# A change to a kernel

A Trainium2 kernel in Tile for eight cores. Each change is traced through the code before it is run; then its result is given, and at the end why.

## The inputs

From the reference program:

~~~python
D_MODEL = 1024
BATCH = 1
SEQ = 256
DEPTH = 2
N_MIXERS = 2
N_CONV_LAYERS = (DEPTH + 1) // 2
N_POOL_LAYERS = DEPTH // 2
CONV_WIDTH = 3
POOL_WINDOWS = (2, 4, 8, 16)
N_POOL_GROUPS = len(POOL_WINDOWS)
POOL_GROUP_W = D_MODEL // N_POOL_GROUPS
N_KEYS = 128
N_EXPERTS = N_KEYS * N_KEYS
PEER_HEADS = 8
PEER_TOPK = 16
D_QUERY = 256
D_HALF = D_QUERY // 2
TOK_CHUNK = 128
N_MOD = 6
EPS = 1e-6
kernel_name = "hybrid_shortconv_pool_peer_adaln"
_drawn_inputs = setup_float32
def setup_float32(seed: int = 0) -> dict:
    key = jax.random.key(0)
    ks = jax.random.split(key, 20)
    D = D_MODEL
    nrm = lambda k, shape, s: jax.random.normal(k, shape, jnp.float32) * s
    inv = D ** -0.5
    return {
        "x": nrm(ks[0], (BATCH, SEQ, D), 1.0),
        "c": nrm(ks[1], (BATCH, D), 1.0),
        "norm1_g": 1.0 + nrm(ks[2], (DEPTH, D), 0.05),
        "norm2_g": 1.0 + nrm(ks[3], (DEPTH, D), 0.05),
        "w_mod": nrm(ks[4], (DEPTH, D, N_MOD * D), 0.5 * inv),
        "b_mod": nrm(ks[5], (DEPTH, N_MOD * D), 0.02),
        "conv_w_in": nrm(ks[6], (N_CONV_LAYERS, D, 3 * D), inv),
        "conv_w": nrm(ks[7], (N_CONV_LAYERS, CONV_WIDTH, D), CONV_WIDTH ** -0.5),
        "conv_w_out": nrm(ks[8], (N_CONV_LAYERS, D, D), inv),
        "pool_w_in": nrm(ks[9], (N_POOL_LAYERS, D, D), inv),
        "pool_w_grp": nrm(ks[10], (N_POOL_LAYERS, N_POOL_GROUPS, POOL_GROUP_W, POOL_GROUP_W), POOL_GROUP_W ** -0.5),
        "pool_scale": 1.0 + nrm(ks[11], (N_POOL_LAYERS, D), 0.1),
        "pool_w_out": nrm(ks[12], (N_POOL_LAYERS, D, D), inv),
        "peer_w_q": nrm(ks[13], (DEPTH, D, PEER_HEADS * D_QUERY), inv),
        "peer_k1": nrm(ks[14], (DEPTH, N_KEYS, D_HALF), D_HALF ** -0.5),
        "peer_k2": nrm(ks[15], (DEPTH, N_KEYS, D_HALF), D_HALF ** -0.5),
        "peer_u": nrm(ks[16], (DEPTH, N_EXPERTS, D), inv),
        "peer_v": nrm(ks[17], (DEPTH, N_EXPERTS, D), 0.5),
        "final_g": 1.0 + nrm(ks[18], (D,), 0.05),
    }
def setup_float32(seed=0):
    import zlib
    import numpy as np
    out = dict(_drawn_inputs(seed))
    spreads = {}
    factors = {}
    for name, (base, spread) in spreads.items():
        noise = np.random.default_rng([zlib.crc32(name.encode()), seed]).standard_normal(out[name].shape)
        drawn = base * np.exp(spread * noise) if base else spread * noise
        out[name] = __import__('jax').numpy.asarray(drawn.astype(out[name].dtype))
    for name, factor in factors.items():
        out[name] = (out[name] * factor).astype(out[name].dtype)
    return out
def setup_inputs():
    return {k: jnp.asarray(v).astype(jnp.bfloat16) for k, v in setup_float32(0).items()}
~~~

## The kernel

This version passes the check below. Parts that the changes do not touch are left out, as marked.

~~~python
import contextlib
import numpy as np
import concourse.bass as bass
from concourse import mybir
BF = mybir.dt.bfloat16
F32 = mybir.dt.float32
I32 = mybir.dt.int32
ACT = mybir.ActivationFunctionType
OP = mybir.AluOpType
AX = mybir.AxisListType
ENG = mybir.EngineType
GROUPS = [list(range(8))]
# ... lines 13 to 19 stand in the diff
    return {
        "conv_w": (None, None, ALL),
        "conv_w_out": (None, None, ALL),
        "pool_w_in": (None, None, ALL),
        "pool_w_out": (None, None, ALL),
        "peer_w_q": (None, None, ALL),
        "peer_u": (None, ALL, None),
        "peer_v": (None, ALL, None),
    }
def kernel(tc, ins, outs):
    nc = tc.nc
    out = outs[0]
    pid = nc.sync.partition_id()
    cnt = np.zeros((8, 128, 260), np.float32)
    for r in range(8):
        g = r // 2
        cnt[r, :, 0:256] = 1.0 / np.minimum(np.arange(256) + 1, WINDOWS[g])
        for s in range(4):
            cnt[r, :, 256 + s] = 1.0 if s <= g else 0.0
    cnt_dram = nc.inline_tensor(cnt, name="pool_cnt")
    with contextlib.ExitStack() as es:
        W = es.enter_context(tc.sbuf_pool(name="w", bufs=1))
        PU = es.enter_context(tc.psum_pool(name="pu", bufs=2))
        PT = es.enter_context(tc.psum_pool(name="pt", bufs=2))
        PV = es.enter_context(tc.psum_pool(name="pv", bufs=2))
        PS = es.enter_context(tc.psum_pool(name="ps", bufs=2))
        es.enter_context(tc.manual_schedule())
        def T(shape, dt, name, tag=None, bufs=1):
            return W.tile(shape, dt, name=name, tag=tag or name, bufs=bufs)
        loads = []
        def dep(a, b):
            tc.add_manual_dep(a.ins, b.ins.name, mybir.DependencyInfo(mybir.DependencyClass.Sync, mybir.DependencyReason.DATA), reason="throttle")
        def load(dst, src, after=None):
            i = nc.sync.dma_start(out=dst, in_=src)
            if len(loads) >= IN_FLIGHT:
                dep(i, loads[-IN_FLIGHT])
            if after is not None:
                dep(i, after)
            loads.append(i)
            return i
        warm = T([128, 1], F32, "warm")
        nc.vector.memset(warm[:], 0.0)
        nc.scalar.activation(warm[:], warm[:], ACT.Gelu)
        rowa = T([104, 128], BF, "rowa")
        nc.scalar.dma_start(out=rowa[96:104, :], in_=ins["c"][:, :].rearrange("o (k p) -> (o k) p", p=128))
        nc.scalar.dma_start(out=rowa[0:96, :], in_=ins["b_mod"][:, :].rearrange("l (k p) -> (l k) p", p=128))
        xin = T([128, 2, 1024], BF, "xin", tag="grecv0")
        x_src = ins["x"][0, :, :].rearrange("(i p) d -> p i d", p=128)
        wm_src = [ins["w_mod"][l, :, :].rearrange("(k p) n -> p k n", p=128) for l in range(2)]
        wma = T([128, 8, 256], BF, "wma", tag="wp")
        load(xin[:, 0, :], x_src[:, 0, :])
        load(xin[:, 1, :], x_src[:, 1, :])
# ... lines 72 to 88 stand in the diff
        nc.gpsimd.iota(idx_n[:], pattern=[[0, 2], [1, 128]], base=0, channel_multiplier=0)
        idx_c = T([128, NCAND], I32, "idx_c")
        off = 0
        for lo, hi, n in BLOCKS:
            m = (hi - lo) * n
            nc.gpsimd.iota(idx_c[:, off:off + m].rearrange("p (a b) -> p a b", b=n), pattern=[[16, hi - lo], [1, n]], base=16 * lo, channel_multiplier=0)
# ... lines 95 to 100 stand in the diff
                inc = cc.remote_dma_broadcast_einops(every[:], mine[:], remote_sem=recv, repeat=pattern)
                cc.wait_inc(recv, inc, acquire=[every[:]])
        def alltoall(dst, src, pattern="R p S f -> S p R f"):
            with tc.collective(replica_groups=GROUPS, shared_outs=[dst[:]], sems=1) as cc:
# ... lines 105 to 122 stand in the diff
        nc.vector.tensor_copy(ca[:], pca[:])
        th = T([128, 8], F32, "th")
        nc.scalar.activation(th[:], ca[:, 96:104], ACT.Tanh, scale=0.5)
        nc.vector.tensor_scalar(th[:], th[:], 0.5, 0.5, op0=OP.mult, op1=OP.add)
        cact = T([128, 8], BF, "cact")
        nc.vector.tensor_tensor(cact[:], th[:], ca[:, 96:104], OP.mult)
        def gemv(wm, n, name):
            ps = PS.tile([128, n], F32, name="pmod", tag="s")
            for j in range(n):
# ... lines 132 to 162 stand in the diff
            src = ins["peer_w_q"][l, :, :].rearrange("(k p) n -> p k n", p=128)
            for k in range(0, 8, 4):
                load(wq[:, k:k + 4, :], src[:, k:k + 4, :])
            load(kin[:, 0, :], ins["peer_k1"][l, :, :])
            load(kin[:, 1, :], ins["peer_k2"][l, :, :])
            return wq, kin
        uT = [T([128, 16, 8, 128], BF, f"uT{l}") for l in range(2)]
# ... lines 170 to 176 stand in the diff
                vv[l] = T([128, 16, 1024], BF, f"vv{l}", tag="vv")
            load(vv[l][:, n, :], ins["peer_v"][l, n * 128:(n + 1) * 128, :])
        def flip(l, n, eng="act"):
            pt = PT.tile([128, 8, 128], BF, name="pt", tag="pt")
            for k in range(8):
                nc.tensor.transpose(pt[:, k, :], un[l][n][:, k * 128:(k + 1) * 128], ident[:])
            if eng == "act":
                nc.scalar.copy(uT[l][:, n], pt[:])
            else:
                nc.vector.tensor_copy(uT[l][:, n], pt[:])
        q0 = load_q(0)
        for n in range(6):
            load_u(0, n)
        for n in range(6, 16):
            load_u(0, n)
            load_v(0, n - 6)
        for n in range(10, 16):
            load_v(0, n)
        def scale_col(dst, m, g0):
            nc.vector.tensor_scalar(dst, m, 1.0, None, op0=OP.add)
            nc.vector.tensor_tensor(dst, dst, cb[:, g0:g0 + 8], OP.mult)
        pcb = PS.tile([128, 51], BF, name="pcb", tag="s")
        nc.tensor.transpose(pcb[:], rowb[:], ident[0:51, 0:51])
        cb = T([128, 51], F32, "cb")
        nc.vector.tensor_copy(cb[:], pcb[:])
        ma = T([128, 16], F32, "ma")
        nc.vector.tensor_tensor(ma[:], mod0a[:].rearrange("p r j -> p (r j)"), ca[:, 0:16], OP.add)
        A0 = T([128, 8], F32, "A0")
        scale_col(A0[:], ma[:, 8:16], 0)
        h0 = T([128, 8, 256], BF, "h0", tag="grecv1")
        for q in range(2):
            pt = PT.tile([128, 4, 256], BF, name="pt", tag="pt")
            for k in range(4):
                for i in range(2):
                    nc.tensor.transpose(pt[:, k, i * 128:(i + 1) * 128], xn[:, i, (4 * q + k) * 128:(4 * q + k + 1) * 128], ident[:])
            for k in range(4):
                kk = 4 * q + k
                if k % 2 == 0:
                    nc.vector.tensor_scalar(h0[:, kk, :], pt[:, k, :], A0[:, kk:kk + 1], ma[:, kk:kk + 1], op0=OP.mult, op1=OP.add)
                else:
# ... lines 217 to 223 stand in the diff
        nc.scalar.copy(cg[:], pcu[:, 0, :])
        v = T([128, 272], F32, "v", tag="f1")
        nc.vector.memset(v[:, 0:2], 0.0)
        nc.vector.tensor_tensor(v[:, 2:258], cg[:], pcu[:, 1, :], OP.mult)
        cv = T([128, 272], F32, "cv", tag="f2")
        nc.vector.tensor_scalar(cv[:, 0:256], v[:, 0:256], cb[:, 48:49], None, op0=OP.mult)
        nc.vector.scalar_tensor_tensor(cv[:, 0:256], v[:, 1:257], cb[:, 49:50], cv[:, 0:256], op0=OP.mult, op1=OP.add)
        nc.vector.scalar_tensor_tensor(cv[:, 0:256], v[:, 2:258], cb[:, 50:51], cv[:, 0:256], op0=OP.mult, op1=OP.add)
        gs = T([128, 256], BF, "gs")
        nc.vector.tensor_tensor(gs[:], cv[:, 0:256], pb[:], OP.mult)
        ga = T([128, 8, 256], BF, "ga", tag="gsend1")
        gather(ga, gs)
        px = PS.tile([128, 8, 32], BF, name="px", tag="s")
        for k in range(8):
# ... lines 238 to 244 stand in the diff
            n = x.shape[-1]
            tmp = T([128, 8, n], F32, "addg", tag=f"addg{n}")
            nc.vector.tensor_tensor(tmp[:], y, bc(gate, n), OP.mult)
            nc.vector.tensor_tensor(x, x, tmp[:], OP.add)
        def columns_out(w, a, gate, l, fill=None):
            py = PU.tile([128, 256], F32, name="py", tag="u")
            for k in range(8):
                nc.tensor.matmul(py[:], w[:, k, :], a[:, k, :], start=k == 0, stop=k == 7)
            ys = T([128, 8, 32], BF, f"ys{l}", tag="ys")
            nc.vector.tensor_copy(ys[:], py[:].rearrange("p (r t) -> p r t", r=8))
            yr = T([128, 8, 32], BF, f"yr{l}", tag="yr")
            alltoall(yr, ys)
            if fill:
# ... lines 258 to 263 stand in the diff
            nc.scalar.activation(sq[:], xr[:], ACT.Square)
            ps = PS.tile([128, 32], F32, name="pn", tag="s")
# ... lines 266 to 272 stand in the diff
            else:
                nc.vector.tensor_tensor(xa[:], xa[:], rb, OP.mult)
                nc.vector.tensor_tensor(dst, xa[:], bc(b, 32), OP.add)
        mb = T([128, 32], F32, "mb")
        nc.vector.tensor_tensor(mb[:], mod0b[:].rearrange("p r j -> p (r j)"), ca[:, 16:48], OP.add)
        A02 = T([128, 8], F32, "A02")
        scale_col(A02[:], mb[:, 16:24], 16)
        def fold_keys(l, wq, kin):
            pk = PS.tile([128, 2, 128], BF, name="pk", tag="s")
            for s in range(2):
                nc.tensor.transpose(pk[:, s, :], kin[:, s, :], ident[:])
            kT = T([128, 2, 128], BF, f"kT{l}", tag="kT")
            nc.scalar.copy(kT[:], pk[:])
            wp = T([128, 8, 2, 128], BF, f"wp{l}", tag="wp")
            wqT = []
            for s in range(2):
                wqT.append(T([128, 8, 128], BF, f"wqT{l}{s}", tag=("po0", "grecv1")[s]))
                pq = PT.tile([128, 8, 128], BF, name="pq", tag="pt")
                for k in range(8):
                    nc.tensor.transpose(pq[:, k, :], wq[:, k, s * 128:(s + 1) * 128], ident[:])
                nc.scalar.copy(wqT[s][:], pq[:])
                yield wp
            for s in range(2):
                for h in range(2):
                    pw = PT.tile([128, 4, 128], F32, name="pw", tag="pt")
                    for k in range(4):
                        nc.tensor.matmul(pw[:, k, :], wqT[s][:, 4 * h + k, :], kT[:, s, :], start=True, stop=True)
                    nc.scalar.copy(wp[:, 4 * h:4 * h + 4, s, :], pw[:])
                yield wp
        class Half:
            def __init__(self, l, i):
                self.l, self.i = l, i
            def R(self, shape, dt, name):
                return T(shape, dt, f"{name}{self.l}{self.i}", tag=f"{name}{self.i}")
            def scores(self, hT, wp):
                self.ps = PS.tile([128, 2, 128], F32, name="sc", tag="s")
                for k in range(8):
                    nc.tensor.matmul(self.ps[:], hT[:].rearrange("p r (j i) k -> p i (r j) k", i=2)[:, self.i, :, k], wp[:, k], start=k == 0, stop=k == 7)
            def top_keys(self):
                R = self.R
                sp = R([128, 2, 128], I32, "sp")
                nc.vector.scalar_tensor_tensor(sp[:], self.ps[:].bitcast(I32), -128, idx_n[:], op0=OP.bitwise_and, op1=OP.bitwise_or)
                spf = sp[:].bitcast(F32)
                v16 = self.v16 = R([128, 2, 16], F32, "v16")
                tmp = R([128, 2, 128], F32, "tmp")
                for s in range(2):
                    nc.vector.max(v16[:, s, 0:8], spf[:, s, :])
                for s in range(2):
                    nc.vector.match_replace(tmp[:, s, :], v16[:, s, 0:8], spf[:, s, :], -3.0e38)
                for s in range(2):
                    nc.vector.max(v16[:, s, 8:16], tmp[:, s, :])
            def top_pairs(self):
                R, v16 = self.R, self.v16
                cand = R([128, NCAND], F32, "cand")
                off = 0
                for lo, hi, n in BLOCKS:
                    m = (hi - lo) * n
                    nc.vector.tensor_tensor(cand[:, off:off + m].rearrange("p (a b) -> p a b", b=n),
                                            v16[:, 0, lo:hi].unsqueeze(2).to_broadcast([128, hi - lo, n]),
                                            v16[:, 1, 0:n].unsqueeze(1).to_broadcast([128, hi - lo, n]), OP.add)
                    off += m
                cp = R([128, NCAND], I32, "cp")
                nc.vector.scalar_tensor_tensor(cp[:], cand[:].bitcast(I32), -256, idx_c[:], op0=OP.bitwise_and, op1=OP.bitwise_or)
                cpf = cp[:].bitcast(F32)
                s16 = self.s16 = R([128, 16], F32, "s16")
                ctmp = R([128, NCAND], F32, "ctmp")
                nc.vector.max(s16[:, 0:8], cpf)
                nc.vector.match_replace(ctmp[:], s16[:, 0:8], cpf, -3.0e38)
                ii = R([128, 2, 16], I32, "ii")
                nc.vector.tensor_scalar(ii[:], v16[:].bitcast(I32), 127, None, op0=OP.bitwise_and)
                nc.vector.max(s16[:, 8:16], ctmp[:])
                self.idx = R([128, 2, 16], BF, "idx")
                nc.vector.tensor_copy(self.idx[:], ii[:])
                dd = R([128, 16], F32, "dd")
                nc.vector.tensor_scalar(dd[:], s16[:], s16[:, 0:1], 0.5, op0=OP.subtract, op1=OP.mult)
                self.tt = R([128, 16], F32, "tt")
                nc.scalar.activation(self.tt[:], dd[:], ACT.Tanh)
            def choices(self):
                R, s16, tt = self.R, self.s16, self.tt
                ab = R([128, 2, 16], I32, "ab")
                nc.vector.tensor_scalar(ab[:, 0, :], s16[:].bitcast(I32), 255, 4, op0=OP.bitwise_and, op1=OP.logical_shift_right)
                nc.vector.tensor_scalar(ab[:, 1, :], s16[:].bitcast(I32), 15, None, op0=OP.bitwise_and)
# ... lines 355 to 358 left out
                nc.vector.tensor_scalar(den[:], tt[:], -1.0, 1.0, op0=OP.mult, op1=OP.add)
                for s in range(2):
                    nc.vector.tensor_tensor(oh[:, s], oh[:, s], self.idx[:, s, :].unsqueeze(1).to_broadcast([128, 16, 16]), OP.mult)
                nc.vector.reciprocal(den[:], den[:])
                pk = R([128, 16, 3], BF, "pk")
                with nc.allow_low_precision("indices up to 127 are exact in bf16"):
                    nc.vector.tensor_reduce(pk[:].rearrange("p k q -> p q k")[:, 0:2, :], oh[:], AX.X, OP.add)
                ex = R([128, 16], F32, "ex")
                zz = R([128, 1], F32, "zz")
                nc.vector.scalar_tensor_tensor(ex[:], tt[:], 1.0, den[:], op0=OP.add, op1=OP.mult, accum_out=zz[:])
                nc.vector.reciprocal(zz[:], zz[:])
                nc.vector.tensor_scalar(pk[:, :, 2], ex[:], zz[:, 0:1], None, op0=OP.mult)
# ... lines 371 to 375 left out
            def listed(self):
                pl = PS.tile([128, 3, 16], F32, name="pl", tag="s")
                for q in range(3):
                    nc.tensor.matmul(pl[:, q, :], self.tk[:, :, :, q].rearrange("j h k -> j (h k)"), ident[0:16, 0:16], start=True, stop=True)
                self.sel = T([128, 3, 16], BF, "sel", tag=f"sel{self.i}")
                nc.vector.tensor_copy(self.sel[:], pl[:])
                self.gsend = T([128, 8, 16, 16], BF, "gsend", tag=f"gsend{self.i}")
            def one_hots(self, c):
                def cols8(q):
                    return self.sel[:, q, 8 * c:8 * c + 8].unsqueeze(1).to_broadcast([128, 128, 8])
                oa = T([128, 128, 8], BF, "oa", bufs=2)
                ob = T([128, 128, 8], BF, "ob", bufs=2)
                nc.vector.tensor_tensor(oa[:], iota_r[:], cols8(0), OP.is_equal)
                nc.vector.tensor_tensor(ob[:], iota_r[:], cols8(1), OP.is_equal)
                nc.vector.tensor_tensor(oa[:], oa[:], cols8(2), OP.mult)
                self.oab = oa, ob
            def gates(self, c):
                oa, ob = self.oab
                for q in range(2):
                    pg = PT.tile([128, 4, 128], F32, name="pg", tag="pt")
                    for j in range(4):
                        nc.tensor.matmul(pg[:, j, :], ob[:, :, 4 * q + j], oa[:, :, 4 * q + j], start=True, stop=True)
                    jj = 8 * c + 4 * q
                    nc.scalar.copy(self.gsend[:, :, :, jj:jj + 4], pg[:].rearrange("p j (s e) -> p s e j", s=8))
                if c == 1:
                    self.grecv = T([128, 8, 16, 16], BF, f"grecv{self.l}{self.i}", tag=f"grecv{self.i}")
                    alltoall(self.grecv, self.gsend, "R p S e j -> S p R e j")
            def gated(self, act, q):
                if q == 0:
                    self.a = T([128, 16, 8, 16], BF, f"am{self.l}{self.i}", tag=f"gsend{self.i}")
                    self.po = T([128, 8, 8, 16], BF, f"po{self.l}{self.i}", tag=f"po{self.i}")
                av = act[:].rearrange("p e i (r j) -> p e i r j", r=8)[:, :, self.i]
                gv = self.grecv[:].rearrange("p r e j -> p e r j")
                e = 4 * q
                nc.vector.tensor_tensor(self.a[:, e:e + 4], av[:, e:e + 4], gv[:, e:e + 4], OP.mult)
            def values(self, d):
                l, i = self.l, self.i
                if d % 4 == 0:
                    self.pv = PV.tile([128, 4, 8, 16], F32, name="pv", tag="pv")
                for e in range(16):
                    nc.tensor.matmul(self.pv[:, d % 4], vv[l][:, e, d * 128:(d + 1) * 128], self.a[:, e], start=e == 0, stop=e == 15)
                if d % 4 == 3:
                    nc.scalar.copy(self.po[:, :, d - 3:d + 1, :], self.pv[:].rearrange("p d r j -> p r d j"))
                if d == 7:
                    self.rv = T([128, 8, 8, 16], BF, f"rv{l}{i}", tag=f"rv{i}")
                    alltoall(self.rv, self.po, "R p S k t -> S p R k t")
            def collect(self, gate):
                pr = PS.tile([128, 8, 16], F32, name="pr", tag="s")
                for r in range(8):
                    nc.tensor.matmul(pr[:], ident[:], self.rv[:, r], start=r == 0, stop=r == 7)
                add_gated(pr[:], gate, xr[:].rearrange("p k (j i) -> p i k j", i=2)[:, self.i])
        def peer(l, wp, a2, b2, g2, flips, places, in_values, tail, before):
            hm = T([128, 32, 8], BF, f"hm{l}", tag="hm")
# ... lines 429 to 434 stand in the diff
            for i in range(2):
                h[i].scores(hT, wp)
            act = T([128, 16, 2, 128], BF, f"act{l}", tag="act")
            hv = hT[:].rearrange("p r (j i) k -> p i (r j) k", i=2)
            steps = [
                h[0].top_keys, h[0].top_pairs, h[0].choices, h[1].top_keys,
                h[0].listed, lambda: h[0].one_hots(0), lambda: h[0].gates(0), lambda: h[0].one_hots(1), lambda: h[0].gates(1),
                h[1].top_pairs, h[1].choices, lambda: h[0].gated(act, 0), lambda: h[0].gated(act, 1), lambda: h[0].gated(act, 2), lambda: h[0].gated(act, 3),
                h[1].listed, lambda: h[1].one_hots(0), lambda: h[1].gates(0), lambda: h[1].one_hots(1), lambda: h[1].gates(1),
            ]
            pu = None
            n = 0
            for e in range(16):
                if e in flips:
                    for x in flips[e]:
                        flip(l, x)
                if e % 2 == 0:
                    pu = PU.tile([128, 2, 256], F32, name="pu", tag="u")
                for k in range(8):
                    nc.tensor.matmul(pu[:, e % 2, :], uT[l][:, e, k, :], hv[:, :, :, k], start=k == 0, stop=k == 7)
                if e % 2 == 1:
                    nc.scalar.activation(act[:, e - 1:e + 1].rearrange("p e i t -> p e (i t)"), pu[:], ACT.Gelu)
                while n < len(steps) and n < len(places) and places[n] <= e:
                    steps[n]()
                    n += 1
            for d in range(8):
                while n < len(steps) and places[n] <= 16 + d:
                    steps[n]()
                    n += 1
                h[0].values(d)
            for q in range(4):
                h[1].gated(act, q)
            for d in range(8):
                h[1].values(d)
                if d == 3:
                    h[0].collect(g2)
                if d in in_values:
                    in_values[d]()
            if tail:
                tail()
            h[1].collect(g2)
# ... lines 476 to 485 stand in the diff
            load(pwi[:], ins["pool_w_in"][0, :, :].rearrange("(k p) n -> p k n", p=128))
# ... lines 487 to 496 stand in the diff
            scale_col(A1[:, 0, :], m1[:, 8:16], 8)
            scale_col(A1[:, 1, :], m1[:, 32:40], 24)
        def layer1_fold():
# ... lines 500 to 506 stand in the diff
                for x in range(8):
                    gi, o = 4 * hh + x // 2, x % 2
                    nc.tensor.transpose(pg[:, x, :], grp[:, gi // 2, gi % 2, o * 128:(o + 1) * 128], ident[:])
                nc.scalar.copy(gT[:, 4 * hh:4 * hh + 4].rearrange("p a o n -> p (a o) n"), pg[:])
            for hh in range(2):
                pm = PT.tile([128, 4, 128], F32, name="pm", tag="pt")
                for x in range(4):
                    gi = 4 * hh + x
                    for o in range(2):
                        nc.tensor.matmul(pm[:, x, :], gT[:, gi, o, :], pwo[:, 2 * (gi // 2) + o, :], start=o == 0, stop=o == 1)
                nc.scalar.copy(mcol[:, 4 * hh:4 * hh + 4, :], pm[:])
# ... lines 518 to 535 stand in the diff
        h1 = T([128, 32, 8], BF, "h1", tag="hm")
# ... lines 537 to 544 stand in the diff
        wins = [T([128, 272], F32, f"win{s}", tag=f"f{s % 2}") for s in range(2)]
        up = T([128, 272], F32, "up", tag="f2")
        for t in (up, *wins):
            nc.gpsimd.memset(t[:, 0:16], 0.0)
        nc.vector.tensor_copy(up[:, 16:272], pup[:])
        src = up
        for s in range(4):
            dst = wins[s % 2]
            n = 1 << s
            nc.vector.scalar_tensor_tensor(dst[:, 16:272], src[:, 16 - n:272 - n], cnt_sb[:, 256 + s:257 + s], src[:, 16:272], op0=OP.mult, op1=OP.add)
            src = dst
        nc.vector.tensor_tensor(src[:, 16:272], src[:, 16:272], cnt_sb[:, 0:256], OP.mult)
        pooled = T([128, 256], BF, "pooled", tag="gs")
# ... lines 558 to 570 stand in the diff
        for k in range(8):
            j, b = k // 2, k % 2
            nc.tensor.transpose(pf[32 * j:32 * j + 32, b * 128:(b + 1) * 128], fin[:, k, :], ident[:])
        fo = T([128, 256], BF, "fo", tag="gs")
        nc.vector.tensor_copy(fo[:], pf[:])
        fall = T([128, 8, 256], BF, "fall", tag="hT")
        gather(fall, fo)
        for j in range(4):
            eng = nc.sync if j % 2 == 0 else nc.scalar
            eng.dma_start(out=out[0, :, j * 256:(j + 1) * 256].rearrange("(r t) f -> t r f", r=8), in_=fall[32 * j:32 * j + 32])
~~~

## The check

Each version is built for the chip and then run in the instruction-level simulator with its race detector on. The run must end, and the outputs must be finite and agree with the reference within bounds. A version can fail by a data race, a semaphore race, a deadlock, NaN or inf, wrong values, a read of memory that it has not written, or a refusal by the build. The simulator fills memory that was never written with NaN and refuses most reads of bytes that still belong to an earlier tile. Tile gives a tile its slot at its first write; tiles of one tag take their slots in the order in which the code first writes them, while other ready work may be reordered; a deadlock over slots is found when the kernel is built. The race detector takes semaphore waits and drains, with what follows from them, as order. Queue order serves between TensorE's matmuls and transposes, except in the row-tile case below; on another engine it does not order a compute instruction's write after an earlier compute instruction's read, whatever the distance. It also counts as data races, when nothing orders them, two engines on one PSUM bank and 32-partition quadrant, reads included; two matmuls from different row tiles of one tiling mode into one bank and quadrant; and two Pool instructions in which different Q7 cores both read or both write the same 16 partitions, the cores being counted from each operand's start partition. A wait on an engine's compute instruction covers its earlier compute instructions. Most reads of SBUF or PSUM bytes last written under another tensor's name are refused, padding included.

## Change 1, to the kernel above

~~~diff
--- before.py
+++ after.py
@@ -13,7 +13,7 @@
 ALL = ("core_a", "core_b", "hbm")
 EPS = 1e-6
 WINDOWS = (2, 4, 8, 16)
-IN_FLIGHT = 4
+IN_FLIGHT = 3
 BLOCKS = ((0, 2, 16), (2, 8, 5), (8, 16, 1))
 NCAND = sum((hi - lo) * n for lo, hi, n in BLOCKS)
 def input_shard_spec():
@@ -72,17 +72,14 @@
         for k in range(0, 8, 4):
             wma_in = load(wma[:, k:k + 4, :], wm_src[0][:, k:k + 4, bass.ds(pid * 256, 256)])
         rowb = T([51, 128], BF, "rowb")
-        nc.scalar.dma_start(out=rowb[0:16, :], in_=ins["norm1_g"][:, :].rearrange("l (k p) -> (l k) p", p=128))
-        nc.scalar.dma_start(out=rowb[16:32, :], in_=ins["norm2_g"][:, :].rearrange("l (k p) -> (l k) p", p=128))
-        nc.scalar.dma_start(out=rowb[32:40, :], in_=ins["final_g"][:].rearrange("(k p) -> k p", p=128))
-        nc.scalar.dma_start(out=rowb[40:48, :], in_=ins["pool_scale"][:, :].rearrange("o (k p) -> (o k) p", p=128))
-        nc.scalar.dma_start(out=rowb[48:51, :], in_=ins["conv_w"][0, :, :])
         ident = T([128, 128], BF, "ident")
         nc.gpsimd.memset(ident[:], 1.0)
         nc.gpsimd.affine_select(out=ident[:], in_=ident[:], compare_op=OP.is_equal, fill=0.0, base=0,
                                 pattern=[[-1, 128]], channel_multiplier=1)
         ones = T([128, 128], BF, "ones")
         nc.vector.memset(ones[:], 1.0)
+        spun = T([128, 384], BF, "spun")
+        nc.vector.memset(spun[:], 0.0)
         iota_r = T([128, 128, 8], BF, "iota_r")
         nc.gpsimd.iota(iota_r[:], pattern=[[1, 128], [0, 8]], base=0, channel_multiplier=0, allow_small_or_imprecise_dtypes=True)
         idx_n = T([128, 2, 128], I32, "idx_n")
@@ -95,6 +92,11 @@
             off += m
         iota16 = T([128, 16], I32, "iota16")
         nc.gpsimd.iota(iota16[:], pattern=[[1, 16]], base=0, channel_multiplier=0)
+        nc.gpsimd.dma_start(out=rowb[0:16, :], in_=ins["norm1_g"][:, :].rearrange("l (k p) -> (l k) p", p=128))
+        nc.gpsimd.dma_start(out=rowb[16:32, :], in_=ins["norm2_g"][:, :].rearrange("l (k p) -> (l k) p", p=128))
+        nc.gpsimd.dma_start(out=rowb[32:40, :], in_=ins["final_g"][:].rearrange("(k p) -> k p", p=128))
+        nc.gpsimd.dma_start(out=rowb[40:48, :], in_=ins["pool_scale"][:, :].rearrange("o (k p) -> (o k) p", p=128))
+        nc.gpsimd.dma_start(out=rowb[48:51, :], in_=ins["conv_w"][0, :, :])
         def gather(every, mine, pattern="R p f -> S p R f"):
             with tc.collective(replica_groups=GROUPS, shared_outs=[every[:]], sems=1) as cc:
                 (recv,) = cc.sems
@@ -105,18 +107,17 @@
                 (recv,) = cc.sems
                 inc = cc.remote_dma_broadcast_einops(dst[:], src[:], remote_sem=recv, rearrange=pattern)
                 cc.wait_inc(recv, inc, acquire=[dst[:]])
-        def rsqrt(dst, src, name):
-            n = src.shape[-1]
-            ms = T([128, n], F32, f"ms_{name}", tag=f"ms{n}")
-            t = T([128, n], F32, f"nt_{name}", tag=f"nt{n}")
-            nc.vector.tensor_scalar(ms[:], src, 1.0 / 1024, EPS, op0=OP.mult, op1=OP.add)
-            yi = dst.bitcast(I32)
-            nc.vector.tensor_scalar(yi, ms[:].bitcast(I32), 1, 0x7fffffff, op0=OP.logical_shift_right, op1=OP.bitwise_xor)
-            nc.vector.tensor_scalar(yi, yi, 0x5f3759df - 0x7fffffff, None, op0=OP.add)
-            for _ in range(2):
-                nc.vector.tensor_tensor(t[:], dst, dst, OP.mult)
-                nc.vector.scalar_tensor_tensor(t[:], t[:], -0.5, ms[:], op0=OP.mult, op1=OP.mult)
-                nc.vector.scalar_tensor_tensor(dst, t[:], 1.5, dst, op0=OP.add, op1=OP.mult)
+        eps = T([128, 1], F32, "eps")
+        nc.vector.memset(eps[:], EPS)
+        def table(func):
+            nc.scalar.activation(warm[:], warm[:], func)
+        def rsqrt(dst, src):
+            nc.scalar.activation(dst, src, ACT.Sqrt, scale=1.0 / 1024, bias=eps[:])
+            nc.vector.reciprocal(dst, dst)
+        scratch = PV.tile([128, 512], F32, name="scratch", tag="pv")
+        def spin(n):
+            for _ in range(n):
+                nc.tensor.matmul(scratch[:, 0:384], ones[:], spun[:], start=True, stop=True)
         pca = PS.tile([128, 104], BF, name="pca", tag="s")
         nc.tensor.transpose(pca[:], rowa[:], ident[0:104, 0:104])
         ca = T([128, 104], F32, "ca")
@@ -132,31 +133,40 @@
                 for k in range(8):
                     nc.tensor.matmul(ps[:, j:j + 1], wm[:, k, j * 128:(j + 1) * 128], cact[:, k:k + 1], start=k == 0, stop=k == 7)
             mine = T([128, n], F32, f"mm_{name}")
+            every = T([128, 8, n], F32, f"me_{name}")
+            return ps, mine, every
+        def gemv_all(wm, n, name):
+            ps, mine, every = gemv(wm, n, name)
             nc.vector.tensor_copy(mine[:], ps[:])
-            every = T([128, 8, n], F32, f"me_{name}")
             gather(every, mine)
             return every
+        spin(4)
+        mod0a = gemv(wma, 2, "0a")
+        table(ACT.Sqrt)
         ssum = T([128, 2], F32, "ssum")
         xn = T([128, 2, 1024], BF, "xn", tag="gsend0")
         junk = T([128, 2, 1024], BF, "junk", tag="hT")
         rst = T([128, 2], F32, "rst")
         nc.scalar.activation(junk[:, 0, :], xin[:, 0, :], ACT.Square, accum_out=ssum[:, 0:1])
         nc.vector.scalar_tensor_tensor(junk[:, 1, :], xin[:, 1, :], 1.0, xin[:, 1, :], op0=OP.mult, op1=OP.mult, accum_out=ssum[:, 1:2])
-        rsqrt(rst[:], ssum[:], "x")
+        mod0a_sent = nc.vector.tensor_copy(mod0a[1][:], mod0a[0][:])
+        gather(mod0a[2], mod0a[1])
+        rsqrt(rst[:], ssum[:])
         nc.scalar.activation(xn[:, 0, :], xin[:, 0, :], ACT.Copy, scale=rst[:, 0:1])
         nc.vector.tensor_scalar(xn[:, 1, :], xin[:, 1, :], rst[:, 1:2], None, op0=OP.mult)
-        mod0a = gemv(wma, 2, "0a")
+        mod0a = mod0a[2]
+        spin(6)
         cwin = T([128, 3, 8, 128], BF, "cwin", tag="act")
         cw_src = ins["conv_w_in"][0, :, :].rearrange("(k p) n -> p k n", p=128)
-        for n, q in enumerate((1, 2, 0)):
-            load(cwin[:, q, :, :], cw_src[:, :, bass.ds(pid * 128 + 1024 * q, 128)], after=wma_in if n == 1 else None)
+        for n, q in enumerate((2, 1, 0)):
+            load(cwin[:, q, :, :], cw_src[:, :, bass.ds(pid * 128 + 1024 * q, 128)], after=mod0a_sent if n == 1 else None)
         cwo = T([128, 8, 128], BF, "cwo", tag="pwo")
         load(cwo[:], ins["conv_w_out"][0, :, :].rearrange("(k p) n -> p k n", p=128))
+        wmb = T([128, 8, 512], BF, "wmb", tag="wm")
+        for k in range(0, 8, 2):
+            load(wmb[:, k:k + 2, :], wm_src[0][:, k:k + 2, bass.ds(pid * 512 + 2048, 512)])
         xown_in = T([32, 1024], BF, "xown_in", tag="po0")
         load(xown_in[:], ins["x"][0, bass.ds(pid * 32, 32), :])
-        wmb = T([128, 8, 512], BF, "wmb", tag="wm")
-        for k in range(0, 8, 4):
-            load(wmb[:, k:k + 4, :], wm_src[0][:, k:k + 4, bass.ds(pid * 512 + 2048, 512)])
         def load_q(l):
             wq = T([128, 8, 256], BF, f"wq{l}", tag="wq")
             kin = T([128, 2, 128], BF, f"kin{l}", tag="kin")
@@ -170,7 +180,7 @@
         vv = [None, None]
         un = [[], []]
         def load_u(l, n):
-            un[l].append(T([128, 1024], BF, "un", bufs=3))
+            un[l].append(T([128, 1024], BF, "un", bufs=5))
             load(un[l][n][:], ins["peer_u"][l, n * 128:(n + 1) * 128, :])
         def load_v(l, n):
             if n == 0:
@@ -217,7 +227,7 @@
                     nc.scalar.activation(h0[:, kk, :], pt[:, k, :], ACT.Identity, scale=A0[:, kk:kk + 1], bias=ma[:, kk:kk + 1])
         pb = PU.tile([128, 256], F32, name="pb", tag="u")
         pcu = PU.tile([128, 2, 256], F32, name="pcu", tag="u")
-        for q, dst in ((1, pcu[:, 0, :]), (2, pcu[:, 1, :]), (0, pb[:])):
+        for q, dst in ((2, pcu[:, 1, :]), (1, pcu[:, 0, :]), (0, pb[:])):
             for k in range(8):
                 nc.tensor.matmul(dst, cwin[:, q, k, :], h0[:, k, :], start=k == 0, stop=k == 7)
         cg = T([128, 256], F32, "cg", tag="f0")
@@ -238,7 +248,7 @@
             nc.tensor.transpose(px[:, k, :], xown_in[:, k * 128:(k + 1) * 128], ident[0:32, 0:32])
         xr = T([128, 8, 32], F32, "xr")
         nc.scalar.copy(xr[:], px[:])
-        mod0b = gemv(wmb, 4, "0b")
+        mod0b = gemv_all(wmb, 4, "0b")
         def bc(col, n):
             return col.unsqueeze(2).to_broadcast([128, 8, n])
         def add_gated(y, gate, x):
@@ -258,6 +268,7 @@
                 fill()
             add_gated(yr[:], gate, xr[:])
         def normed(dst, a, b):
+            table(ACT.Sqrt)
             xa = T([128, 8, 32], F32, "xa")
             nc.gpsimd.tensor_tensor(xa[:], xr[:], bc(a, 32), OP.mult)
             sq = T([128, 8, 32], BF, "sq")
@@ -266,7 +277,7 @@
             for k in range(8):
                 nc.tensor.matmul(ps[:], ones[:], sq[:, k, :], start=k == 0, stop=k == 7)
             r = T([128, 32], F32, "rstd")
-            rsqrt(r[:], ps[:], "n")
+            rsqrt(r[:], ps[:])
             rb = r[:].unsqueeze(1).to_broadcast([128, 8, 32])
             if b is None:
                 nc.vector.tensor_tensor(dst, xa[:], rb, OP.mult)
@@ -429,6 +440,7 @@
             normed(hm[:].rearrange("p t k -> p k t"), a2, b2)
             hT = T([128, 8, 32, 8], BF, f"hT{l}", tag="hT")
             gather(hT, hm, "R p t k -> S p R t k")
+            table(ACT.Gelu)
             for f in before:
                 f()
             h = [Half(l, i) for i in range(2)]
@@ -476,10 +488,8 @@
         later = {}
         def layer1_loads():
             wm1 = later["wm1"] = T([128, 8, 768], BF, "wm1", tag="wm")
-            for k in range(0, 8, 2):
-                load(wm1[:, k:k + 2, :], wm_src[1][:, k:k + 2, bass.ds(pid * 768, 768)])
-            grp = later["grp"] = T([128, 4, 2, 256], BF, "grp")
-            load(grp[:], ins["pool_w_grp"][0, :, :, :].rearrange("g (i p) o -> p g i o", p=128))
+            for k in range(8):
+                load(wm1[:, k:k + 1, :], wm_src[1][:, k:k + 1, bass.ds(pid * 768, 768)])
             pwo = later["pwo"] = T([128, 8, 128], BF, "pwo")
             load(pwo[:], ins["pool_w_out"][0, :, :].rearrange("(k p) n -> p k n", p=128))
             pwi = later["pwi"] = T([128, 8, 128], BF, "pwi")
@@ -487,10 +497,15 @@
             cnt_sb = later["cnt"] = T([128, 260], F32, "cnt_sb")
             load(cnt_sb[:], cnt_dram[bass.ds(pid, 1), :, :].rearrange("o p n -> (o p) n"))
             later["q1"] = load_q(1)
-            for n in range(16):
+            for n in range(5):
+                load_u(1, n)
+        def layer1_loads2():
+            grp = later["grp"] = T([128, 4, 2, 256], BF, "grp", tag="gsend0")
+            load(grp[:], ins["pool_w_grp"][0, :, :, :].rearrange("g (i p) o -> p g i o", p=128))
+            for n in range(5, 16):
                 load_u(1, n)
         def layer1_mods():
-            every = gemv(later["wm1"], 6, "1")
+            every = gemv_all(later["wm1"], 6, "1")
             m1 = later["m1"] = T([128, 48], F32, "m1")
             nc.vector.tensor_tensor(m1[:], every[:].rearrange("p r j -> p (r j)"), ca[:, 48:96], OP.add)
             A1 = later["A1"] = T([128, 2, 8], F32, "A1")
@@ -500,7 +515,7 @@
             pwo, grp = later["pwo"], later["grp"]
             for k in range(8):
                 nc.scalar.activation(pwo[:, k, :], pwo[:, k, :], ACT.Copy, scale=cb[:, 40 + k:41 + k])
-            mcol = later["mcol"] = T([128, 8, 128], BF, "mcol")
+            mcol = later["mcol"] = T([128, 8, 128], BF, "mcol", tag="rv0")
             gT = T([128, 8, 2, 128], BF, "gT", tag="grecv0")
             for hh in range(2):
                 pg = PT.tile([128, 8, 128], BF, name="pgt", tag="pt")
@@ -518,18 +533,22 @@
         def layer1_keys():
             for wp in fold_keys(1, *later["q1"]):
                 later["wp1"] = wp
+        fold = fold_keys(0, *q0)
+        next(fold)
+        later["wp0"] = next(fold)
+        flip(0, 0, "dve")
+        next(fold)
+        next(fold)
         def conv_fill():
-            for x in fold_keys(0, *q0):
-                later["wp0"] = x
-            flip(0, 0)
             flip(0, 1)
+            flip(0, 2)
         columns_out(cwo, ga, mb[:, 0:8], 0, fill=conv_fill)
         layer1_loads()
         peer(0, later["wp0"], A02[:], mb[:, 8:16], mb[:, 24:32],
-             flips={e: [e + 4] for e in range(0, 12)},
-             places=[0, 0, 1, 2, 6, 6, 8, 8, 10, 10, 11, 13, 13, 13, 15, 16, 16, 17, 18, 19],
-             in_values={1: layer1_mods, 5: layer1_fold}, tail=layer1_keys,
-             before=[lambda: flip(0, 2), lambda: flip(0, 3)])
+             flips={e: [e + 7] for e in range(0, 9)},
+             places=[0, 0, 1, 2, 4, 4, 6, 6, 7, 7, 8, 13, 13, 13, 13, 13, 13, 15, 15, 17],
+             in_values={0: layer1_loads2, 1: layer1_mods}, tail=layer1_fold,
+             before=[lambda: flip(0, 3), lambda: flip(0, 4), lambda: flip(0, 5), lambda: flip(0, 6)])
         for n in range(16):
             load_v(1, n)
         m1, A1, cnt_sb = later["m1"], later["A1"], later["cnt"]
@@ -537,8 +556,7 @@
         normed(h1[:].rearrange("p t k -> p k t"), A1[:, 0, :], m1[:, 0:8])
         hA = T([128, 8, 32, 8], BF, "hA", tag="hT")
         gather(hA, h1, "R p t k -> S p R t k")
-        for n in range(0, 4):
-            flip(1, n)
+        layer1_keys()
         pup = PU.tile([128, 256], F32, name="pup", tag="u")
         for k in range(8):
             nc.tensor.matmul(pup[:], later["pwi"][:, k, :], hA[:, :, :, k], start=k == 0, stop=k == 7)
@@ -558,13 +576,13 @@
         nc.vector.tensor_tensor(pooled[:], src[:, 16:272], up[:, 16:272], OP.subtract)
         pa = T([128, 8, 256], BF, "pa", tag="gsend1")
         gather(pa, pooled)
-        for n in range(4, 8):
+        for n in range(0, 6):
             flip(1, n)
-        columns_out(later["mcol"], pa, m1[:, 16:24], 1, fill=lambda: [flip(1, n) for n in (8, 9)])
+        columns_out(later["mcol"], pa, m1[:, 16:24], 1, fill=lambda: [flip(1, n) for n in (6, 7)])
         peer(1, later["wp1"], A1[:, 1, :], m1[:, 24:32], m1[:, 40:48],
-             flips={e: [e + 12] for e in range(0, 4)},
+             flips={e: [e + 11] for e in range(0, 5)},
              places=[0, 0, 1, 4, 6, 6, 9, 9, 11, 11, 13, 15, 15, 15, 15, 17, 17, 19, 19, 21],
-             in_values={}, tail=None, before=[lambda: flip(1, 10), lambda: flip(1, 11)])
+             in_values={}, tail=None, before=[lambda: flip(1, 8), lambda: flip(1, 9), lambda: flip(1, 10)])
         fin = T([128, 8, 32], BF, "fin")
         normed(fin[:], cb[:, 32:40], None)
         pf = PS.tile([128, 256], BF, name="pf", tag="s")
~~~

### Trace

1. Hunks in order.
 - `IN_FLIGHT` goes from 4 to 3.
 - The five `rowb` loads move from the Activation queue to the Pool queue. `spun` [128,384] is new.
 - `rsqrt` becomes a `Sqrt` activation plus `reciprocal`. `eps`, `table` and `spin` are new, with a PSUM tile `scratch` on tag `pv`.
 - `gemv` is split; `mod0a` is sent later than its matmuls. The `cwin` order is 2,1,0, with `after=mod0a_sent`. `wmb` is loaded in four pieces, and `xown_in` comes after it.
 - `un` gets 5 slots.
 - `table` calls appear in `normed` and `peer`.
 - Layer 1 loads are split; `grp` goes to tag `gsend0`, `mcol` to tag `rv0`.
 - `fold_keys(0)` runs before `columns_out`. `flips`, `places`, `in_values`, `tail` and `before` change. `layer1_keys` moves after `hA`'s gather.

2. Space. `un` grows by 2 x 2048 = 4096 B; `spun` adds 768 and `eps` 4. `grp` (4*2*256*2 = 4096) and `mcol` (2048) give up slots of their own; the old `ms`/`nt` tiles (8+8+128+128) go. The net is about 1548 B less per partition, before padding. `gsend0` already holds 4096 B tiles and `rv0` 2048 B ones, so neither tag grows. Space is not a fault.

3. `rowb` on Pool. The copies are bf16 to bf16 into rows 0:16, 16:32, 32:40, 40:48, 48:51: 51 rows in all, matching `rowb` [51,128]. There is no cast or transpose, so either descriptor path serves. The first reader is `nc.tensor.transpose(pcb[:], rowb[:], ...)`, under the same name; all 51 rows are written before it in the code.

4. `rsqrt`. The input is `ssum` in SBUF or `ps` in PSUM; ScalarE reads both, with `bias=eps[:]` at [128,1] fp32, written by `nc.vector.memset(eps[:], EPS)`. It computes sqrt(s/1024 + 1e-6), then the reciprocal on VectorE. This is the same value as before within the table error; the Trainium skill's page on ScalarE measures sqrt at most 58 ULP off on [1,2). `warm` is 0 after memset, and Gelu(0) and Sqrt(0) are both 0, so `table` keeps it finite.

5. `spin`. `scratch[:, 0:384]` is 1536 B of one bank. `ones` is [128,128] and `spun` [128,384], both set before. Every matmul has `start=True, stop=True`, the writers are all TensorE in one tile position, and nothing reads it. Does it starve `pv`? There are two slots, and its last writer is `spin(6)`, long before the first `values`. It is free by then.

6. `mod0a`. The tuple is (ps, mine, every). `mod0a_sent` copies ps into mine, then `gather(mod0a[2], mod0a[1])`, then `mod0a = mod0a[2]`. The `ma` line uses `mod0a[:]` on the gathered [128,8,2] tile. The second `cwin` load waits for that copy; the copy needs `wma` and vector work on `xin`, both loaded earlier on the sync queue. No circle forms.

7. `cwin` order. Loads and matmuls go 2,1,0; q=2 still lands in `pcu[:,1,:]` and q=1 in `pcu[:,0,:]`. Each group starts and stops before the next, so the second `start` in the shared bank clears only the bits of a finished group.

8. `fold_keys(0)`. The yields are one per s in the first loop and one per s in the second, four in all. Four `next` calls run both transposes and both folds, so `wp0` is complete. The tags `po0` (last `xown_in`, read by the `px` transposes) and `grecv1` (last `h0`, read by conv) are past their readers.

9. `un` with 5 slots. Layer 0 flips are 0, then 1,2, then 3 to 6, then e+7 for e=0..8 giving 7..15: sixteen. `load_u(0,5)` waits for flip 0, and `load_u(0,15)` for flip 10 at e=3; flip 15 comes at e=8, before use at e=15. Layer 1: 0..5, 6,7, 8,9,10, then e+11 for e=0..4. `load_u(1,4)` takes the slot that flip(0,15) frees, and `load_u(1,5)` the one flip(1,0) frees. Nothing that flip(1,0) needs is queued behind that load: `grp`, `wm1`, `pwo`, `pwi`, `q1` all come before it. No slot deadlock.

10. `grp` and `mcol`. `grp` is first written after `h[1].values(0)`; the prior `gsend0` tile is `am00`, last read in `h[0].values(7)`. `mcol` is written in `layer1_fold`, now the tail, after `h[0].collect` read `rv00` at d==3. Both have their readers behind them. `layer1_keys` finds `po00`, `grecv01` and `wp0` likewise finished.

11. `places` for layer 0. Steps by index: 0 to 3 are the first line; 4 `listed`, 5 and 6 are `one_hots(0)`, `gates(0)`, 7 and 8 the second pair; 9 and 10 are `h[1].top_pairs`, `h[1].choices`; 11 to 14 are `gated(act, 0..3)`; 15 to 19 are half 1's.
The new list has 20 entries: 0,0,1,2,4,4,6,6,7,7,8,13,13,13,13,13,13,15,15,17. Index 14 holds 13. In the old list index 14 held 15. Does `gated(act, 3)` then read `act` too early?

12. The loop by hand. At e=1 the activation writes `act[:, 0:2]`; at e=7, `act[:, 6:8]`; at e=13, `act[:, 12:14]`. After that line at e=13, `while ... places[n] <= e` runs indices 11 to 16. `gated(act, q)` has `e = 4 * q` and reads `av[:, e:e + 4]`: q=0 reads 0..3, q=1 reads 4..7, q=2 reads 8..11, all written. q=3 reads 12..15. Rows 14 and 15 are written only by the e=15 activation, `act[:, e - 1:e + 1]` = `act[:, 14:16]`, which stands later in the code.

13. Could something reorder that? Dependencies follow code order, so the VectorE read comes with no writer to wait for, and the later Gelu becomes a write after that read. Two more entries of e are therefore read unwritten. The slot's earlier holder is `cwin` on tag `act` (3*8*128*2 = 6144 B), while `act` is 16*2*128*2 = 8192 B. Rows e=14,15 lie at bytes 7168 to 8191, beyond `cwin`, if the slot starts both at one offset. They are therefore memory never written, filled with NaN, inside a tile whose other bytes are written. Either way the read is of bytes this tile has not written.

14. The remaining entries. Half 1's `listed`, `one_hots`, `gates` need only its own `choices` at 8. `h[1].gated` runs after the whole loop, so its reads are complete. Layer 1's list keeps index 14 at 15, as required.

15. Weighing. One fault is certain on every schedule: layer 0's `gated(act, 3)` at e=13 reads `act[:, 14:16]` before its only writer. The other places close. Left to run, the product would put NaN into `am00`, but the read itself is met first. The forecast is a refused read of memory never written.

Verdict before the run: it reads memory that it has not written, or goes out of bounds (chance of passing: 3 in 100).

### Result

The version read memory that it had not written, or went out of bounds.

~~~text
concourse.bass_interp.WorkerFailure: Worker process crashed during simulation: 1 (exit code 1), 3 (exit code 1), 4 (exit code 1), 5 (exit code 1), 7 (exit code 1), 8 (exit code 1)
Worker 1 raised RuntimeError: Attempt to read data for sbuf tensor act0_626 (id: 90) accessed memory that's partially uninitialized
(The other workers' errors are in this exception's `raised`, and on stderr.)
~~~

## Trying a fix

Step 12 found it: the message's `act0_626`, partially uninitialized, is layer 0's `act`, whose rows 14 and 15 `gated(act, 3)` reads at e=13. Index 14 must be 15; the `while` takes steps in order, so 15 and 16 follow it.

~~~diff
--- before.py
+++ after.py
@@ -547,5 +547,5 @@
         peer(0, later["wp0"], A02[:], mb[:, 8:16], mb[:, 24:32],
              flips={e: [e + 7] for e in range(0, 9)},
-             places=[0, 0, 1, 2, 4, 4, 6, 6, 7, 7, 8, 13, 13, 13, 13, 13, 13, 15, 15, 17],
+             places=[0, 0, 1, 2, 4, 4, 6, 6, 7, 7, 8, 13, 13, 13, 15, 15, 15, 15, 15, 17],
              in_values={0: layer1_loads2, 1: layer1_mods}, tail=layer1_fold,
              before=[lambda: flip(0, 3), lambda: flip(0, 4), lambda: flip(0, 5), lambda: flip(0, 6)])
~~~

At e=15 the Gelu into `act[:, 14:16]` stands before the loop that now runs `gated(act, 3)`, so all sixteen rows are written. The list keeps 20 entries in rising order, and the steps keep their order, so no slot changes hands differently. No tile or byte is added. The remaining risk is a second fault that the early crash hid, in the moved loads, the reused tags or the new square root; the trace closes these. Chance of passing: 85 in 100.

The patched version passed the check.

The run confirms the cure: `gated(act, 3)` now follows the last Gelu, and nothing hidden showed; the patched version was not run on a chip. It gives up half 1's `listed` and `one_hots(0)` at e=13, which now wait for e=15 in layer 0. Index 14 need not be exactly 15: 16, with the entries after it no smaller, would also run `gated(act, 3)` after the e=15 Gelu and before `h[0].values(0)`. Moving `gated(act, 3)` behind those two steps in `steps` would not be enough alone: it would stand at index 16, which is 13 in layer 0's failing list and would have to be at least 15. In layer 1 index 16 is 17, which would run it after `h[0].values(0)` has read its rows of `self.a`, so that list would need a change too. No run tested the change's other hunks alone.

## Why change 1 failed

The rule is in the check's own text: a version can fail by a read of memory that it has not written. Dependencies are drawn from the order of the code, so a reader traced before a writer does not wait for that writer. Before the change, layer 0's `places` put the last `gated` slice at 15, and the loop ran it just after that trip's Gelu.

On a chip (not run) the multiply would take whatever bytes lay there in place of the last two expert rows, because a dependency drawn from code order makes the Gelu wait for the read. The output would be wrong.

The trace in hindsight. The forecast of the failure was right. Steps 11 and 12 decided it, and they hold. Step 2's figure holds as it is stated, before padding: `grp` and `mcol` free 4096 + 2048 = 6144 B and `ms`/`nt` 272 B, against 4096 + 768 + 4 = 4868 B added, and 6416 - 4868 is 1548. Step 13 named one offset for `cwin` and `act` only as a condition, and its conclusion did not rest on it. The version reached the simulator, so the build had found no deadlock over slots, as step 9 said. The patched version then passed with the PSUM lines unchanged, in agreement with steps 5 and 7.

To carry over. When a list of step positions is retimed in an interleaved loop, map each index to its step and compare the rows that step reads with the last trip whose write precedes it in the code.
